# A change to a kernel

A Trainium2 kernel in raw Bass. Each change is traced through the code before it is run; then its result is given, and at the end why.

## The inputs

From the reference program:

~~~python
D_MODEL = 1024
BATCH = 1
SEQ = 256
DEPTH = 2
N_A = DEPTH // 2
N_B = DEPTH - N_A
N_DENSE = (DEPTH + 1) // 2
N_MOE = DEPTH // 2
GLA_HEADS = 4
GLA_DK = D_MODEL // 2 // GLA_HEADS
GLA_DV = D_MODEL // GLA_HEADS
GLA_QK = GLA_HEADS * GLA_DK
GLA_V = GLA_HEADS * GLA_DV
GLA_GATE_RANK = 16
GLA_GATE_NORM = 16.0
GLA_CHUNK = 64
GLA_IN = 2 * GLA_QK + GLA_V + GLA_GATE_RANK + GLA_V
SB_HEADS = 8
SB_HEAD_DIM = D_MODEL // SB_HEADS
SB_BLOCK = 128
FFN_DIM = 2816
N_EXPERTS = 8
TOP_K = 2
EXPERT_DIM = 3584
RMS_EPS = 1e-6
HEAD_DIM = 64
A_HEADS = 16
A_WIDTH = A_HEADS * HEAD_DIM
DILATED_PAIRS = ((128, 1), (512, 4), (2048, 16))
B_HEADS = D_MODEL // (2 * HEAD_DIM)
B_QK_WIDTH = 2 * B_HEADS * HEAD_DIM
B_V_DIM = 2 * HEAD_DIM
B_WIDTH = B_HEADS * B_V_DIM
IN_WIDTHS = (A_WIDTH, A_WIDTH, A_WIDTH, A_WIDTH,
             B_QK_WIDTH, B_QK_WIDTH, B_WIDTH, B_WIDTH,
             D_MODEL, D_MODEL)
IN_TOTAL = sum(IN_WIDTHS)
ROPE_THETA = 500000.0
ROPE_DIM = HEAD_DIM // 4
def setup_inputs(seed=0):
    out = dict(first_inputs(seed))
    for name, value in second_inputs(seed + 1).items():
        if name != "x":
            out[name + "_2"] = value
    return out
def setup_inputs(seed=0):
    import zlib
    import numpy as np
    out = dict(_drawn_inputs(seed))
    spreads = {}
    factors = {'norm_w_2': 3.996, 'lambda_k1_2': 3.127, 'subln_w_2': 8.0}
    for name, (base, spread) in spreads.items():
        noise = np.random.default_rng([zlib.crc32(name.encode()), seed]).standard_normal(out[name].shape)
        drawn = base * np.exp(spread * noise) if base else spread * noise
        out[name] = jnp.asarray(drawn.astype(out[name].dtype))
    for name, factor in factors.items():
        out[name] = (out[name] * factor).astype(out[name].dtype)
    return out
~~~

## The kernel

This version passes the check below. Parts that the changes do not touch are left out, as marked.

~~~python
import math
from contextlib import ExitStack, nullcontext
import concourse.bass as bass
from concourse import mybir
F32 = mybir.dt.float32
F32R = mybir.dt.float32r
I32 = mybir.dt.int32
ALU = mybir.AluOpType
ACT = mybir.ActivationFunctionType
AX = mybir.AxisListType.X
P = 128
D = 1024
S = 256
TT = S // P
KC = D // P
EPS = 1e-6
SUB_EPS = 1e-5
GLA_H, GLA_DK, GLA_DV, GLA_C, GLA_RANK = 4, 128, 256, 64, 16
GLA_QK, GLA_V = GLA_H * GLA_DK, GLA_H * GLA_DV
# ... lines 20 to 24 left out
FC = 256
# ... lines 26 to 28 left out
A_H, A_HD = 16, 64
B_H, B_HD = 8, 64
NEG = -1e30
SLOT = 4 * 512
SPLIT = 3
# ... lines 34 to 37 left out
G_ATTN0, G_FFN0, G_KV, G_ATTN1, G_FFN1, G_HY0, G_HY1 = (KC * i for i in range(7))
G_BGATE = 7 * KC
G_HEAD = G_BGATE + GLA_H
# ... lines 41 to 50 left out
def room(ctx, nc, name, shape, dt=F32):
    tensor = ctx.enter_context(nc.sbuf_tensor(name, shape, dt))
    rest = -(-(-math.prod(shape[1:]) // 8) * 32) % LINE
    if rest:
        ctx.enter_context(nc.sbuf_tensor(name + "_rest", [P, rest // 4], F32))
# ... lines 56 to 58 left out
        self.sem = ctx.enter_context(nc.semaphore(name))
# ... lines 60 to 66 left out
        self.of = {}
# ... lines 68 to 78 left out
class Stream:
    def __init__(self, nc, ctx, prefix, high, low):
        self.nc, self.ctx, self.prefix, self.high, self.low = nc, ctx, prefix, high, low
# ... lines 82 to 88 left out
        self.last = {}
# ... lines 90 to 95 left out
    def sem(self, slot):
        if slot not in self.landing:
            self.landing[slot] = self.ctx.enter_context(self.nc.semaphore(f"{self.prefix}landed_{slot}"))
# ... lines 99 to 107 left out
        self.last[name] = n
# ... lines 109 to 122 left out
    def round_tile(self, act, place, memory, landed, value, before):
# ... lines 124 to 126 left out
        self.nc.scalar.activation(self.high[:, place, FIRST], memory[:, FIRST], ACT.Copy).then_inc(self.rounded_first, 1)
        self.nc.scalar.activation(self.high[:, place, SECOND], memory[:, SECOND], ACT.Copy).then_inc(self.rounded, 1)
    def rest_of_tile(self, dve, place, memory, rounded):
        dve.wait_ge(self.rounded_first, rounded)
        self.nc.vector.tensor_tensor(self.low[:, place, FIRST], memory[:, FIRST], self.high[:, place, FIRST].bitcast(F32),
                                     ALU.subtract).then_inc(self.split_first, 1)
        dve.wait_ge(self.rounded, rounded)
        self.nc.vector.tensor_tensor(self.low[:, place, SECOND], memory[:, SECOND], self.high[:, place, SECOND].bitcast(F32),
                                     ALU.subtract).then_inc(self.split, 1)
# ... lines 136 to 152 left out
def build(nc, I, out, stop=None, cap=CAP):
    with ExitStack() as ctx:
        K = Core()
        K.nc, K.I, K.ctx, K.cap = nc, I, ctx, cap
        K.block = ctx.enter_context(nc.Block())
        def sb(name, shape, dt=F32):
            return room(ctx, nc, name, shape, dt)
        K.h = sb("h", [P, TT, D])
        K.xT = (sb("xT_high", [P, KC, S], F32R), sb("xT_low", [P, KC, S], F32R))
        K.xn = sb("xn", [P, TT, D])
        K.ring = sb("ring", [P, RING, SLOT])
        high, low = sb("w_high", [P, SPLIT, SLOT], F32R), sb("w_low", [P, SPLIT, SLOT], F32R)
        K.consts = sb("consts_sb", [P, N_CONST])
        K.gains = sb("gains_sb", [P, N_GAINS])
        K.stat, K.sums, K.sums2 = sb("stat", [P, 4, TT]), sb("sums", [P, 2, TT]), sb("sums_again", [P, 2, TT])
        K.rstd, K.rstd1 = sb("rstd", [P, TT]), sb("rstd_first", [P, TT])
        K.bank = [ctx.enter_context(nc.psum_tensor(f"bank{i}", [P, 512], F32)) for i in range(8)]
        K.W = Stream(nc, ctx, "w_", high, low)
        K.s_x0, K.s_x1, K.s_ident, K.s_consts, K.s_out = (ctx.enter_context(nc.semaphore(n)) for n in ("x_loaded_0", "x_loaded_1", "ident_loaded", "consts_loaded", "out_stored"))
        K.mm, K.evac_act, K.evac_dve = (Sem(nc, ctx, n) for n in ("matmul", "evac_act", "evac_dve"))
        K.norm = {n: Sem(nc, ctx, n) for n in ("sumsq", "var", "std", "rstd", "xT_psum", "xT_high", "xT_low", "rowed", "sumsq2", "chain_norm", "std2",
                                               "h_scaled", "scaled_first", "scaled")}
        K.norm["chain"] = K.norm["chain_norm"]
        K.wr = tuple(sb("route_w_" + n, [P, KC, N_EXPERTS], F32R) for n in ("high", "low"))
        K.s_wr_high, K.s_wr_low = (ctx.enter_context(nc.semaphore("route_w_" + n)) for n in ("rounded", "rest"))
        K.gains_twice = sb("gains_twice", [P, KC])
        K.s_twice = ctx.enter_context(nc.semaphore("gains_twice"))
# ... lines 180 to 186 stand in the diff
            "roped", "roped_b", "qk_turned", "q_out", "k_out", "score", "masked", "exp", "weights", "turned", "pT", "values", "silu",
            "first_out", "lam_dot", "lam_exp", "lam", "chain", "chain_b", "values_out", "squared", "head_var", "head_std", "yb", "sigmoid",
            "product", "merged", "ya"):
            K.sems[n] = Sem(nc, ctx, n)
        K.hy = K.sems
        K.const = lambda name: K.consts[:, C_AT[name][0]:C_AT[name][0] + C_AT[name][1]]
        K.ident = K.const("ident")
        K.slots = [(i, K.ring[:, i, :]) for i in range(RING)]
        before_hybrid = ctx.enter_context(ExitStack())
        wide = room(before_hybrid, nc, "ring_wide", [P, RING_WIDE - RING, SLOT], F32)
        K.slots_wide = K.slots + [(RING + i, wide[:, i, :]) for i in range(RING_WIDE - RING)]
# ... lines 198 to 210 left out
def load_inputs(K):
    with nullcontext(K.block) as block:
        @block.sync
        def _(sync):
            x = K.I["x"].rearrange("b (t p) d -> p (b t) d", p=P)
            sync.dma_start(K.h[:, :, 0:512], x[:, :, 0:512]).then_inc(K.s_x0, 16)
            sync.dma_start(K.ident, K.I["consts"][:, 0:P]).then_inc(K.s_ident, 16)
            sync.dma_start(K.gains[:], K.I["gains"]).then_inc(K.s_ident, 16)
# ... lines 219 to 225 stand in the diff
                    sync.dma_start(K.lam_in[:, layer, i, :], K.I[n][layer:layer + 1, :].partition_broadcast(P)).then_inc(K.s_rows, 16)
            sync.dma_start(K.w_router[:], K.I["moe_w_router"][0].rearrange("(k p) n -> p k n", p=P)).then_inc(K.s_router, 16)
def start_turn(K):
    turn = Turn(K, [(K.gains[:, G_ATTN0:G_ATTN0 + KC], K.xT)], ((4, 5), (6, 7)), lambda n, t: ((K.s_x1 if n else K.s_x0), 16))
    with nullcontext(K.block) as block:
# ... lines 231 to 241 left out
        def _(dve):
            dve.wait_ge(K.s_ident, 32)
            K.nc.vector.tensor_tensor(K.gains_twice[:], K.gains[:, G_LAST:G_LAST + KC], K.gains[:, G_HY0:G_HY0 + KC], ALU.mult).then_inc(K.s_twice, 1)
# ... lines 245 to 247 left out
def store(K, out):
    with nullcontext(K.block) as block:
        @block.sync
        def _(sync):
            dst = out.rearrange("b (t p) d -> p (b t) d", p=P)
            for n, t in ((0, 0), (0, 1), (1, 0), (1, 1)):
                cols = slice(512 * n, 512 * (n + 1))
                sync.wait_ge(K.norm["scaled" if t else "scaled_first"].sem, n + 1)
# ... lines 256 to 259 left out
def plan_proj(K, name, n, slots, head=False):
# ... lines 261 to 267 left out
def plan_weights(K):
    I, wide = K.I, K.slots_wide
    K.t_gla = plan_proj(K, "gla_in_tiles", 6, wide, True)
    K.t_gla_out = plan_proj(K, "gla_out_tiles", 2, wide)
    K.t_ffn = {u: K.W.plan(wide, tile_parts(I["ffn_tiles"][i])) for i, u in enumerate(step_order(FFN_STEPS))}
    sb_in = plan_proj(K, "sb_in_tiles", 6, wide, True)
    K.t_sb = [sb_in[:3], sb_in[3:]]
    K.t_sb_out = plan_proj(K, "sb_out_tiles", 2, wide)
def wait_all(eng, waits):
    for sem, n in waits:
        eng.wait_ge(sem, n)
def wait_projected_before(K, eng, beside):
    eng.wait_ge(K.evac_act.sem, beside.act_before)
    eng.wait_ge(K.evac_dve.sem, beside.dve_before)
class Turn:
    def __init__(self, K, targets, banks, ready):
        self.K, self.targets, self.banks, self.ready, self.nt = K, targets, banks, ready, len(targets)
# ... lines 285 to 295 left out
    def scaled(self, eng):
        self.wait(eng, "rstd", 1)
    def pe(self, pe, n):
        K = self.K
# ... lines 300 to 305 left out
    def gain(self, j, n, c):
        return self.targets[j][0][:, 4 * n + c:4 * n + c + 1]
    def act(self, act, n):
        K = self.K
        for j, (_, dst) in enumerate(self.targets):
            for t in range(TT):
# ... lines 312 to 315 left out
                for c in range(4):
                    last = K.nc.scalar.activation(self.piece(dst[0], n, t, c), K.bank[self.banks[n][t]][:, c * P:(c + 1) * P], ACT.Copy,
                                                  scale=self.gain(j, n, c))
                last.then_inc(K.norm["xT_high"].sem, 1)
    def dve(self, dve, n):
        K = self.K
# ... lines 322 to 330 left out
        K = self.K
# ... lines 332 to 343 left out
        self.K.nc.vector.scalar_tensor_tensor(out=self.K.stat[:, 0, :], in0=self.K.sums[:, 0, :], scalar=EPS * D, in1=self.K.sums[:, 1, :],
                                              op0=ALU.add, op1=ALU.add).then_inc(self.K.norm["var"].sem, 1)
# ... lines 346 to 350 left out
        self.K.nc.vector.reciprocal(self.K.rstd[:], self.K.stat[:, 1, :]).then_inc(self.K.norm["rstd"].sem, 1)
class LastNorm(Turn):
    def __init__(self, K, ready, row):
        self.row = row
        Turn.__init__(self, K, [], (), ready)
        for name, n in (("rowed", 3), ("scaled_first", 2), ("scaled", 2)):
            sem = K.norm[name]
            self.base[name] = sem.base
    def times_row(self, dve, n, ts=range(TT)):
        K = self.K
        for t in ts:
            self.wait(dve, "sumsq", 2 * n + t + 1)
            cols = slice(512 * n, 512 * (n + 1))
            K.nc.vector.tensor_tensor(K.h[:, t, cols], K.h[:, t, cols], self.row[:, cols], ALU.mult).then_inc(K.norm["rowed"].sem, 1)
    def total(self, dve):
        self.times_row(dve, 1, (0,))
        Turn.total(self, dve)
    def scale_first(self, act):
        K = self.K
        for n in range(2):
            self.wait(act, "rowed", 2 * n + 1)
            cols = slice(512 * n, 512 * (n + 1))
            K.nc.scalar.activation(K.h[:, 0, cols], K.h[:, 0, cols], ACT.Copy, scale=K.rstd[:, 0:1]).then_inc(K.norm["scaled_first"].sem, 1)
    def scale_second(self, dve):
        K = self.K
        self.wait(dve, "rowed", 2)
        K.nc.vector.tensor_scalar(K.h[:, 1, 0:512], K.h[:, 1, 0:512], K.rstd[:, 1:2], None, ALU.mult).then_inc(K.norm["scaled"].sem, 1)
        K.nc.vector.scalar_tensor_tensor(out=K.h[:, 1, 512:D], in0=K.h[:, 1, 512:D], scalar=K.rstd[:, 1:2], in1=self.row[:, 512:D],
                                         op0=ALU.mult, op1=ALU.mult).then_inc(K.norm["scaled"].sem, 1)
# ... lines 380 to 382 left out
        self.row, self.two = row, {}
# ... lines 384 to 388 left out
        K = self.K
# ... lines 390 to 395 left out
        K = self.K
# ... lines 397 to 401 left out
        K, n = self.K, 0
# ... lines 403 to 418 left out
        K = self.K
# ... lines 420 to 422 left out
        K.nc.vector.tensor_tensor(K.rstd[:], K.stat[:, 3, :], K.rstd1[:], ALU.mult).then_inc(K.norm["rstd"].sem, 1)
# ... lines 424 to 436 left out
        K = self.K
# ... lines 438 to 444 left out
def project(K, blocks, lhs, dst=None, head=None, tail=None, lhs_ready=(), target=lambda j: 0):
# ... lines 446 to 450 left out
    add = dst is None
# ... lines 452 to 534 left out
        last = matmul3(nc, bank[:], tuple(x[:, kk, t * P:(t + 1) * P] for x in lhs), W.operand(place, slice(k * 512, (k + 1) * 512)),
                       start=(kk == 0), stop=(kk == KC - 1))
    return last
def transposes(nc, K, bank, srcs, width=P):
    for j, src in enumerate(srcs):
        last = nc.tensor.transpose(bank[:, j * width:(j + 1) * width], src, K.ident)
    return last
def gla(K, turn):
    nc, W = K.nc, K.W
    with ExitStack() as ctx:
        def sb(name, shape):
            return room(ctx, nc, name, shape, F32)
        def sem(name):
            return K.ctx.enter_context(nc.semaphore(name))
        U = sb("gla_u", [P, TT, 2 * GLA_QK + 2 * GLA_V])
# ... lines 550 to 566 left out
        rows = sb("gla_rstd_rows", [GLA_RANK, S])
# ... lines 568 to 579 left out
        gained = [U[:, i // 2, 512 * (i % 2):512 * (i % 2 + 1)].rearrange("p (k n) -> p k n", k=4) for i in range(4)]
        flat = lambda x: x[:].rearrange("p h s -> p (h s)")
        B = K.bank
# ... lines 583 to 587 left out
        with nullcontext(K.block) as block:
# ... lines 589 to 592 left out
            def _(pe):
# ... lines 594 to 604 left out
                for bank, src in ((0, q), (1, q), (2, k), (3, k)):
                    hh = 2 * (bank % 2)
# ... lines 607 to 625 left out
                for n, banks in ((0, (0, 1)), (1, (2, 3)), (2, (4, 7))):
                    t, rows = n // 2, slice((n % 2) * GLA_C, (n % 2 + 1) * GLA_C)
# ... lines 628 to 633 left out
                for t in range(TT):
                    for hd in range(GLA_H):
                        o = pair(B[2 * t + hd // 2])[:, hd % 2, :]
                        last = nc.tensor.matmul(o, aT[:, t, hd, :], v(t, hd), start=True, stop=True, skip_group_check=True)
                        for half in range(2):
                            n = 2 * t + half
                            if n:
                                rows = slice(half * GLA_C, (half + 1) * GLA_C)
# ... lines 642 to 692 left out
            def _(dve):
# ... lines 694 to 777 left out
                gain = K.gains[:, G_HEAD:G_HEAD + 2].unsqueeze(2).broadcast_to([P, 2, P])
# ... lines 779 to 791 left out
        project(K, K.t_gla_out, K.xT, tail=turn, lhs_ready=[(ev["merged"], 4)])
    return turn
def ffn(K, head):
    nc, W, B = K.nc, K.W, K.bank
# ... lines 796 to 798 left out
    with ExitStack() as ctx:
        sg = room(ctx, nc, "ffn_silu", [P, 2, TT, FC], F32)
        hid = room(ctx, nc, "ffn_hidden", [P, 2, TT, FC], F32)
        hT = [room(ctx, nc, "ffn_hiddenT_" + n, [P, 2, 2, S], F32R) for n in ("high", "low")]
        s_gu, s_silu, s_hid, s_tp, s_high, s_hT, s_down, s_added = (K.ctx.enter_context(nc.semaphore("ffn_" + n)) for n in
                                                   ("gu0", "silu", "hidden", "hiddenT_psum", "hiddenT_rounded", "hiddenT", "down", "added"))
        tail = Turn(K, [(K.gains[:, G_KV:G_KV + KC], K.xT), (K.gains[:, G_ATTN1:G_ATTN1 + KC], K.xq)], ((4, 5), (6, 7)),
                    lambda n, t: (s_added, 2 * n + t + 1))
        with nullcontext(K.block) as block:
# ... lines 808 to 892 left out
            def _(dve):
# ... lines 894 to 897 left out
                def add(n, t):
# ... lines 899 to 936 left out
def stick_breaking(K, head):
    nc, B, W = K.nc, K.bank, K.W
    W3 = 3 * P
    with ExitStack() as ctx:
        def sb(name, shape):
            return room(ctx, nc, name, shape, F32)
        def sem(name):
            return K.ctx.enter_context(nc.semaphore("sb_" + name))
# ... lines 945 to 966 left out
        with nullcontext(K.block) as block:
# ... lines 968 to 1019 left out
            def _(act):
                def turn(i):
                    act.wait_ge(e["turned"], e.at("turned", 2 * i + 1))
                    nc.scalar.activation(qT[:, 2 * i:2 * i + 2, :].rearrange("p h s -> p (h s)"), B[5][:], ACT.Copy).then_inc(e["q_out"], 1)
                def score(i):
                    for g in range(2):
# ... lines 1026 to 1028 left out
                        nc.scalar.activation(la[:, i % 2, g, :], B[g][:, 0:W3], ACT.Abs, scale=SC).then_inc(e["abs"], 1)
                    act.wait_ge(e["abs"], e.at("abs", 2 * i + 2))
                    nc.scalar.activation(flat(la, i), flat(la, i), ACT.Exp, scale=-1.0).then_inc(e["expn"], 1)
# ... lines 1032 to 1036 left out
                def values(i):
                    act.wait_ge(e["values"], e.at("values", i + 1))
                    nc.scalar.activation(oT[0][:, 2 * i:2 * i + 2, :].rearrange("p h s -> p (h s)"), B[4][:], ACT.Copy).then_inc(e["oT_high"], 1)
# ... lines 1040 to 1042 left out
            def _(dve):
# ... lines 1044 to 1046 left out
                def score(i):
# ... lines 1048 to 1055 left out
                    nc.vector.scalar_tensor_tensor(out=flat(keep, i), in0=flat(keep, i), scalar=-1.0, in1=flat(la, i),
                                                   op0=ALU.mult, op1=ALU.subtract).then_inc(e["keep"], 1)
# ... lines 1058 to 1063 left out
                    for g in range(2):
                        nc.vector.scalar_tensor_tensor(out=beta[:, i % 2, g, :], in0=B[g][:, 0:W3], scalar=SC, in1=keep[:, i % 2, g, :],
                                                       op0=ALU.mult, op1=ALU.add).then_inc(e["beta"], 1)
                def stay(i):
                    dve.wait_ge(e["beta"], e.at("beta", 2 * i + 2))
                    for g in range(2):
                        dve.wait_ge(e["stay"], e.at("stay", 2 * i + g + 1))
                        nc.vector.tensor_tensor(beta[:, i % 2, g, :], beta[:, i % 2, g, :], B[2 + g][:, 0:W3], ALU.add).then_inc(e["logw"], 1)
                    dve.wait_ge(e["exp"], e.at("exp", i + 1))
                    nc.vector.tensor_tensor(mw[:, i % 2, :, :], beta[:, i % 2, :, :], mask2, ALU.mult).then_inc(e["weights"], 1)
                def values(i):
                    dve.wait_ge(e["oT_high"], e.at("oT_high", i + 1))
                    high, low = (x[:, 2 * i:2 * i + 2, :].rearrange("p h s -> p (h s)") for x in oT)
                    nc.vector.tensor_tensor(low, B[4][:], high.bitcast(F32), ALU.subtract).then_inc(e["oT"], 1)
# ... lines 1078 to 1081 left out
        tail = Turn(K, [(K.gains[:, G_FFN1:G_FFN1 + KC], K.xT)], ((4, 5), (6, 7)), added(K))
        with nullcontext(K.block) as block:
            @block.scalar
            def _(act):
                act.wait_ge(K.s_router, 16)
                nc.scalar.activation(K.wr[0][:], K.w_router[:], ACT.Copy).then_inc(K.s_wr_high, 1)
            @block.vector
            def _(dve):
                dve.wait_ge(K.s_wr_high, 1)
                nc.vector.tensor_tensor(K.wr[1][:], K.w_router[:], K.wr[0][:].bitcast(F32), ALU.subtract).then_inc(K.s_wr_low, 1)
        project(K, K.t_sb_out, oT, tail=tail, lhs_ready=[(e["oT"], e.at("oT", 4))])
    return tail
def expert_tile(K, e, u):
# ... lines 1095 to 1104 stand in the diff
        self.start = start
SCATTERED = ((2, 0, 0), (7, 1, 0), (3, 0, 1), (6, 1, 1))
def moe(K, head):
    nc, W, B = K.nc, K.W, K.bank
    E, N = N_EXPERTS, MOE_STEPS
    order = step_order(N)
    PER = len(order)
    number = {u: i for i, u in enumerate(order)}
    assert PER % MOE_RING == 0 and PER % SPLIT == 0
    with ExitStack() as ctx:
        def sb(name, shape, dt=F32):
            return room(ctx, nc, "moe_" + name, shape, dt)
        extra = sb("ring", [P, MOE_RING - RING_WIDE, SLOT])
        slots = K.slots_wide + [(RING_WIDE + i, extra[:, i, :]) for i in range(MOE_RING - RING_WIDE)]
        first = len(W.tiles)
        W.slot = 0
        for u in order:
            W.plan(slots, tile_parts(expert_tile(K, 0, number[u])))
        run0 = W.tiles[first:]
        per_slot = {}
        for kind, c in order:
            name = run0[number[kind, c]][1]
            per_slot[name] = per_slot.get(name, 0) + 16
        with nullcontext(K.block) as block:
            @block.sync
            def _(sync):
                sync.wait_ge(W.used, K.t_sb_out[0] + 1)
                W.issue(sync, W.cursor["dve"])
        posm = sb("slot_of", [P, TT, E + 1])
        gate = sb("gate", [P, TT, E + 1])
        table = sb("table", [1, 2 * E + 1], I32)
# ... lines 1136 to 1142 stand in the diff
        hT = (sb("hiddenT_high", [P, 2, 2 * P], F32R), sb("hiddenT_low", [P, 2, 2 * P], F32R))
        y = sb("y", [P, D])
        route(K, posm, gate, table, head)
        G = ExpertSems(nc, K.ctx, "moe_", W, first, lambda u, n: (W.landing[run0[u][1]], n * per_slot[run0[u][1]] + run0[u][2]), 1)
        def make_sel(dve, G, e, slot_numbers):
            for t in range(TT):
                nc.vector.tensor_scalar(sel[:, t, :], slot_numbers, posm[:, t, bass.ds(e, 1)], None, ALU.is_equal)
                ins = nc.vector.tensor_scalar(gsel[:, t, :], slot_numbers, posm[:, t, bass.ds(e, 1)], gate[:, t, bass.ds(e, 1)], ALU.is_equal, ALU.mult)
            ins.then_inc(G.sel, 1)
        def gather(pe, G, n):
            pe.wait_ge(G.sel, n + 1)
            pe.wait_ge(K.s_xn, TT)
            for k in range(KC):
                for t in range(TT):
                    last = nc.tensor.matmul(B[2 + k // 4][:, (k % 4) * P:(k % 4 + 1) * P], K.xn[:, t, k * P:(k + 1) * P], sel[:, t, :],
                                            start=(t == 0), stop=(t == TT - 1))
                if k % 4 == 3:
# ... lines 1160 to 1176 stand in the diff
            for b, t, half in SCATTERED:
                nc.tensor.matmul(B[b][:], gselT[:, t * P:(t + 1) * P], y[:, half * 512:(half + 1) * 512], start=True, stop=True).then_inc(G.sc, 1)
        def scattered(dve, G, m):
            for i, (b, t, half) in enumerate(SCATTERED):
                dve.wait_ge(G.sc, 4 * m + i + 1)
                hv = K.h[:, t, half * 512:(half + 1) * 512]
                nc.vector.tensor_tensor(hv, B[b][:], hv, ALU.add).then_inc(G.add, 1)
# ... lines 1184 to 1189 left out
        def pe_run(pe, G, n, first_step, late):
            F = G.stream
            def gate_up(c, half):
                at = G.first + number["guB" if half else "guA", c]
                if half == 0 and c == 0:
                    pe.wait_ge(G.xg, 2 * n + 2)
                elif half == 0 and c >= 2:
                    pe.wait_ge(G.hid, n * N + c - 1)
# ... lines 1198 to 1204 left out
            def turn(c):
                pe.wait_ge(G.hid, n * N + c + 1)
                transposes(nc, K, B[6][:, (c % 2) * S:(c % 2 + 1) * S], [hid[:, c % 2, f * P:(f + 1) * P] for f in range(2)]).then_inc(G.tp, 1)
            def down(c):
                at = G.first + number["dn", c]
                pe.wait_ge(G.hT, n * N + c + 1)
# ... lines 1211 to 1217 left out
            for c in range(N):
# ... lines 1219 to 1228 left out
                if c == 2:
                    if G.start:
                        pe.wait_ge(G.add, 4 * n + 4)
                    transposes(nc, K, B[7], [gsel[:, t, :] for t in range(TT)]).then_inc(G.gps, 1)
            turn(N - 1)
            down(N - 1)
        def act_run(act, G, n, last_tile, late):
# ... lines 1236 to 1240 left out
            def turned(c):
                act.wait_ge(G.tp, n * N + c + 1)
                if c >= 2:
                    act.wait_ge(G.stream.used, used("dn", c - 2))
                nc.scalar.activation(hT[0][:, c % 2, :], B[6][:, (c % 2) * S:(c % 2 + 1) * S], ACT.Copy).then_inc(G.hh, 1)
            for c in range(N):
# ... lines 1247 to 1250 left out
                if c >= 2:
                    act.wait_ge(G.hid, n * N + c - 1)
                nc.scalar.activation(sg[:, c % 2, :], B[4 + c % 2][:, 0:FC], ACT.Silu).then_inc(G.silu, 1)
# ... lines 1254 to 1262 left out
            nc.scalar.activation(y[:, 0:512], B[0][:], ACT.Copy).then_inc(G.ya, 1)
            split(number["dn", N - 1])
        def dve_run(dve, G, n, last_tile, first_step, third_step, late):
# ... lines 1266 to 1268 left out
            def turned(c):
                dve.wait_ge(G.hh, n * N + c + 1)
                nc.vector.tensor_tensor(hT[1][:, c % 2, :], B[6][:, (c % 2) * S:(c % 2 + 1) * S], hT[0][:, c % 2, :].bitcast(F32),
                                        ALU.subtract).then_inc(G.hT, 1)
            for c in range(N):
# ... lines 1274 to 1278 left out
                dve.wait_ge(G.silu, n * N + c + 1)
                if c >= 2:
                    dve.wait_ge(G.tp, n * N + c - 1)
                nc.vector.tensor_tensor(hid[:, c % 2, :], sg[:, c % 2, :], B[4 + c % 2][:, FC:2 * FC], ALU.mult).then_inc(G.hid, 1)
# ... lines 1283 to 1288 left out
                if c == 2:
                    dve.wait_ge(G.gps, n + 1)
# ... lines 1291 to 1293 left out
            nc.vector.tensor_copy(y[:, 512:], B[1][:]).then_inc(G.yv, 1)
# ... lines 1295 to 1297 left out
        with nullcontext(K.block) as block:
            @block.sync
            def _(sync):
                def load(at, e, tiles):
                    for kind, c in tiles:
                        u = number[kind, c]
# ... lines 1304 to 1309 stand in the diff
            @block.tensor
            def _(pe):
                gather(pe, G, 0)
                with pe.Fori(0, E) as e:
# ... lines 1314 to 1323 left out
            def _(dve):
                make_sel(dve, G, 0, slot_numbers[:, 0:P])
                nc.vector.memset(y[:, 0:512], 0.0).then_inc(G.ya, 1)
                nc.vector.memset(y[:, 512:], 0.0).then_inc(G.yv, 1)
# ... lines 1328 to 1334 left out
        for name, n in per_slot.items():
            W.landed[name] += n * (E - 1)
        for u in order[:SPLIT]:
            W.landed[run0[number[u]][1]] += 16
        W.tiles += [None] * (PER * (E - 1) + SPLIT)
# ... lines 1340 to 1346 stand in the diff
def moe_overflow(K, ctx, table, order, number, slots, run0, make_sel, gather, gathered_act, gathered_dve, scatter, scattered,
                 round_tile, rest_of_tile, pe_run, act_run, dve_run):
    nc, E, PER = K.nc, N_EXPERTS, len(order)
    F = Stream(nc, K.ctx, "over_", K.W.high, K.W.low)
# ... lines 1351 to 1356 left out
    finished = K.ctx.enter_context(nc.semaphore("over_finished"))
    left = K.ctx.enter_context(nc.semaphore("over_left"))
    G = ExpertSems(nc, K.ctx, "over_", F, 0, lambda u, n: (F.landing[run0[u][1]], n * per_slot[run0[u][1]] + landed[u]), 0)
# ... lines 1360 to 1367 left out
    with nullcontext(K.block) as block:
# ... lines 1369 to 1398 left out
        def _(dve):
            def body(e, n):
# ... lines 1401 to 1403 left out
                gathered_dve(dve, G, n)
                dve_run(dve, G, n, PER, lambda: None, lambda: None, lambda: None)
                scattered(dve, G, n)
                dve.wait_ge(G.add, 4 * n + 4)
                dve.sem_inc(finished, 1)
            each(dve, body)
def route(K, posm, gate, table, head):
    nc, B, E = K.nc, K.bank, N_EXPERTS
    with ExitStack() as ctx:
        def sb(name, shape):
            return room(ctx, nc, "route_" + name, shape, F32)
        lg = sb("logits", [P, TT, E])
        ahead = sb("ahead", [P, TT, E, E])
        tie = sb("tie", [P, TT, E, E])
        rank = sb("rank", [P, TT, E])
        ch = sb("chosen", [P, TT, E])
# ... lines 1420 to 1422 left out
        s_mm, s_ch, s_d, s_ex, s_xn, v = (K.ctx.enter_context(nc.semaphore("route_" + n)) for n in
                                         ("matmuls", "chosen", "shifted", "exp", "rows", "chain"))
        K.s_xn = s_xn
        with nullcontext(K.block) as block:
# ... lines 1427 to 1430 left out
            def _(pe):
                pe.wait_ge(K.s_wr_low, 1)
                head.pe(pe, 1)
                for t in range(TT):
                    for k in range(KC):
                        if k % 4 == 0:
                            head.operand(pe, k // 4, t)
                        last = matmul3(nc, B[0][:, t * E:(t + 1) * E], tuple(x[:, k, t * P:(t + 1) * P] for x in K.xT),
                                       tuple(w[:, k, :] for w in K.wr), start=(k == 0), stop=(k == KC - 1))
# ... lines 1440 to 1446 left out
                last.then_inc(s_mm, 1)
            @block.scalar
            def _(act):
# ... lines 1450 to 1458 stand in the diff
            @block.vector
            def _(dve):
                n = 0
# ... lines 1462 to 1466 left out
                head.dve(dve, 1)
                head.total(dve)
                head.dve_rest(dve)
# ... lines 1470 to 1475 stand in the diff
                K.W.prepare(dve, "dve", K.W.ahead())
                other = lg[:].unsqueeze(2).broadcast_to([P, TT, E, E])
                own = lg[:].unsqueeze(3).broadcast_to([P, TT, E, E])
                before = K.const("before").rearrange("p (e f) -> p e f", e=E).unsqueeze(1).broadcast_to([P, TT, E, E])
# ... lines 1480 to 1482 left out
                then(nc.vector.tensor_tensor(ahead[:], ahead[:], tie[:], ALU.add))
# ... lines 1484 to 1486 left out
                nc.vector.tensor_tensor(ex[:], lg[:], st[:, 0, :].unsqueeze(2).broadcast_to([P, TT, E]), ALU.subtract).then_inc(s_d, 1)
# ... lines 1488 to 1507 left out
    K.t_before_a, K.t_beside_a, K.t_beside_b = blocks[:a], blocks[a:b], blocks[b:]
    for n in range(12):
        K.W.plan(K.slots, tile_parts(K.I[f"hy{layer}_tiles"][40 + n]))
class Beside:
    def __init__(self, K, blocks, dst, banks, lhs=None):
        self.K, self.first, self.n, self.dst, self.banks = K, K.W.taken, len(blocks), dst, banks
# ... lines 1514 to 1518 left out
        K, W, j, half = self.K, self.K.W, v // 2, v % 2
# ... lines 1520 to 1527 left out
    def act(self, act, v):
        K, j = self.K, v // 2
        if v % 2:
            act.wait_ge(K.mm.sem, K.mm.at(j + 1))
            K.nc.scalar.activation(self.dst(j, 0), self.banks[0][:], ACT.Copy, scale=K.rstd[:, 0:1]).then_inc(K.evac_act.sem, 1)
        K.W.prepare(act, "act", self.first + v + 1 + SPLIT)
    def dve(self, dve, v):
        K, j = self.K, v // 2
        if v % 2:
            dve.wait_ge(K.W.used, self.first + v + 1)
            K.nc.vector.tensor_scalar(self.dst(j, 1), self.banks[1][:], K.rstd[:, 1:2], None, ALU.mult).then_inc(K.evac_dve.sem, 1)
        K.W.prepare(dve, "dve", self.first + v + 1 + SPLIT)
    def close(self):
        for sem in (self.K.mm, self.K.evac_act, self.K.evac_dve):
# ... lines 1542 to 1552 left out
def hybrid(K, layer, head):
    nc, B, W = K.nc, K.bank, K.W
# ... lines 1555 to 1559 left out
    if layer == 0:
        K.W.slot = 0
        plan_hybrid(K, 0)
        with nullcontext(K.block) as block:
# ... lines 1564 to 1569 left out
            @block.scalar
            def _(act):
                act.wait_ge(K.s_twice, 1)
                head.act(act, 0)
# ... lines 1574 to 1580 stand in the diff
        attention = ctx.enter_context(ExitStack())
        def sb(name, shape, dt=F32, ctx=attention):
            return room(ctx, nc, f"hy{layer}_{name}", shape, dt)
        U = sb("u", [P, TT, 8 * D], ctx=ctx)
        lam = sb("lam", [P, 8], ctx=ctx)
        hs = sb("headstat", [P, 4, TT * B_H], ctx=ctx)
        kT, qT = sb("kT", [P, KC, S]), sb("qT", [P, KC, S])
# ... lines 1588 to 1598 left out
        E = K.hy
# ... lines 1600 to 1614 left out
        def take_q(act, dst, g, n, bank):
            wait(act, "qk_turned", 2 * n + 1)
            nc.scalar.activation(dst(2, 2 * g), B[bank][:], ACT.Copy).then_inc(E["q_out"].sem, 1)
# ... lines 1618 to 1625 left out
        project(K, K.t_before_a, K.xT, section(BEFORE_A), head=head)
# ... lines 1627 to 1633 left out
        with nullcontext(K.block) as block:
# ... lines 1635 to 1688 left out
            def _(act):
                def exp(h):
                    for t, cols in PARTS:
                        wait(act, "masked", 2 * h + t + 1)
                        nc.scalar.activation(sc[:, h % 2, 0, cols], sc[:, h % 2, 0, cols], ACT.Exp, bias=nm[:, h % 2, 0, t:t + 1],
                                             scale=-1.0).then_inc(E["exp"].sem, 1)
# ... lines 1695 to 1712 left out
                        nc.scalar.activation(sec(ZA), sec(ZA), ACT.Silu).then_inc(E["silu"].sem, 1)
# ... lines 1714 to 1718 left out
            def _(dve):
# ... lines 1720 to 1723 left out
                def mask(h):
# ... lines 1725 to 1727 left out
                    for t, cols in PARTS:
                        nc.vector.tensor_tensor_reduce(out=sc[:, h % 2, 0, cols], in0=B[0][:, cols], in1=K.const("dilneg")[:, cols],
                                                       scale=-(A_HD ** -0.5), scalar=3e38, op0=ALU.add, op1=ALU.min,
                                                       accum_out=nm[:, h % 2, 0, t:t + 1]).then_inc(E["masked"].sem, 1)
                def weigh(h):
                    if h >= 2:
                        wait(dve, "turned", h - 1)
                    for t, cols in PARTS:
                        wait(dve, "exp", 2 * h + t + 1)
                        ins = nc.vector.tensor_tensor_reduce(out=pc[:, h % 2, cols], in0=sc[:, h % 2, 0, cols], in1=K.const("dilcount")[:, cols],
                                                             scale=1.0, scalar=0.0, op0=ALU.mult, op1=ALU.add, accum_out=den[:, t, h:h + 1])
# ... lines 1739 to 1755 left out
                        nc.vector.tensor_tensor(y, y, sec(ZA)[:, t, 512 * g:512 * (g + 1)], ALU.mult).then_inc(E["ya"].sem, 1)
# ... lines 1757 to 1806 left out
        with nullcontext(K.block) as block:
# ... lines 1808 to 1842 left out
            def _(act):
                def exp(h):
                    for m in range(2):
                        for t, cols in PARTS:
                            wait(act, "masked", 4 * h + 2 * m + t + 1)
                            nc.scalar.activation(sc[:, h % 2, m, cols], sc[:, h % 2, m, cols], ACT.Exp, bias=nm[:, h % 2, m, t:t + 1],
                                                 scale=-1.0, accum_out=den2[:, h % 2, m, t:t + 1]).then_inc(E["exp"].sem, 1)
                def out(h):
# ... lines 1851 to 1853 left out
                    nc.scalar.activation(pT[:, h % 2, :], B[2][:, 0:W3], ACT.Copy).then_inc(E["pT"].sem, 1)
# ... lines 1855 to 1872 left out
            def _(dve):
# ... lines 1874 to 1877 left out
                def mask(h):
                    if h >= 2:
                        wait(dve, "weights", h - 1)
                    for m in range(2):
                        wait(dve, "score", 2 * h + m + 1)
                        for t, cols in PARTS:
                            nc.vector.tensor_tensor_reduce(out=sc[:, h % 2, m, cols], in0=B[m][:, cols], in1=K.const("causal")[:, cols],
                                                           scale=-(B_HD ** -0.5), scalar=3e38, op0=ALU.add, op1=ALU.min,
# ... lines 1886 to 1915 left out
        ya, yb = (tuple(sb(f"{y}_{half}", [P, KC, S], F32R, ctx) for half in ("high", "low")) for y in ("yaT", "ybT"))
        merged, gate_a, gate_b = sec(QA), sec(VA), sec(ZA)
        flat = lambda b: b[:].rearrange("p (k n) -> p k n", k=4)
        cols = lambda x, j: x[:, 4 * (j % 2):4 * (j % 2) + 4, (j // 2) * P:(j // 2 + 1) * P]
        if layer == 0:
# ... lines 1921 to 1927 stand in the diff
                 ("out", 0, 0), ("out", 1, 0), ("out", 0, 1), ("out", 1, 1)]
        number = {u: v for v, u in enumerate(tiles)}
        ends = [u[:2] for u in tiles if u[2] == 1]
        W.taken += len(tiles)
        with nullcontext(K.block) as block:
# ... lines 1933 to 1936 left out
            def _(pe):
# ... lines 1938 to 1950 left out
                wait(pe, "ya", 0)
# ... lines 1952 to 1983 left out
            def _(act):
                def high(dst, j, bank, n, **scale):
                    wait(act, "turned", n)
                    nc.scalar.activation(cols(dst[0], j), flat(B[bank]), ACT.Copy, **scale).then_inc(E["q_out"].sem, 1)
# ... lines 1988 to 1991 left out
                nc.scalar.activation(sec(ZB), sec(ZB), ACT.Silu).then_inc(E["silu"].sem, 1)
# ... lines 1993 to 2015 left out
            def _(dve):
# ... lines 2017 to 2020 left out
                def low(dst, j, bank, n):
# ... lines 2022 to 2043 left out
                for v, (name, n, half) in enumerate(tiles):
# ... lines 2045 to 2068 left out
                    if v == 1:
                        wait(dve, "lam", 1)
                        for j in range(4):
                            wait(dve, "q_out", j + 5)
                            nc.vector.scalar_tensor_tensor(out=cols(yb[1], j), in0=flat(B[j]), scalar=lam[:, 5:6],
                                                           in1=cols(yb[0], j).bitcast(F32), op0=ALU.mult, op1=ALU.subtract).then_inc(E["k_out"].sem, 1)
# ... lines 2075 to 2092 left out
def step_tiles(w_gate, w_up, w_down, n):
    import numpy as np
    out = []
    for kind, c in step_order(n):
        if kind == "dn":
            t = np.asarray(w_down)[c * FC:(c + 1) * FC].reshape(2, P, D).transpose(1, 0, 2)
        else:
            rows, cols = slice(*((0, 512) if kind == "guA" else (512, 1024))), slice(c * FC, (c + 1) * FC)
# ... lines 2101 to 2103 left out
def weight_tiles(inputs):
    import numpy as np
    I, q = inputs, GLA_QK
# ... lines 2107 to 2120 left out
    arrays = {name: np.stack(t) for name, t in tiles.items()}
# ... lines 2122 to 2126 left out
def constants():
# ... lines 2128 to 2140 left out
    tab["dilneg"] = np.where(count > 0, 0.0, NEG)
    inv = np.float32(1.0) / np.float32(500000.0) ** (np.arange(0, 16, 2, dtype=np.float32) / np.float32(16))
    ang = np.arange(S, dtype=np.float32)[:, None] * inv[None, :]
    lay = lambda a: a.reshape(TT, P, 8).transpose(1, 0, 2).reshape(P, 16)
    tab["cos"], tab["sin"] = lay(np.cos(ang)), lay(np.sin(ang))
    e = np.arange(8)
    tab["before"] = np.broadcast_to((e[None, :] < e[:, None]).reshape(1, 64), (P, 64))
    consts = np.ascontiguousarray(np.concatenate([f(tab[n]) for n, _ in _CONST], 1))
    reset = f(np.arange(GLA_H * S) % GLA_C != 0).reshape(1, -1)
    return consts, reset
def kernel(**inputs):
    import numpy as np
    import concourse.bacc as bacc
# ... lines 2154 to 2160 stand in the diff
        inputs["attn_norm"][0], inputs["ffn_norm"][0], inputs["kv_norm"], inputs["attn_norm"][1], inputs["ffn_norm"][1],
        inputs["norm_w_2"][0], inputs["norm_w_2"][1], inputs["gla_b_gate"][0], inputs["gla_head_norm"][0],
        inputs["subln_w_2"][0], inputs["subln_w_2"][1], inputs["final_norm"])], 1))
    arrays["consts"], arrays["reset"] = constants()
    arrays.update(weight_tiles(inputs))
    aps = {n: nc.dram_tensor("in_" + n, a.shape, F32, kind="ExternalInput").ap() for n, a in arrays.items()}
    out = nc.dram_tensor("out", (1, S, D), F32, kind="ExternalOutput").ap()
    build(nc, aps, out, stop=STOP, cap=CAP)
    r = run(nc, [{"in_" + n: a for n, a in arrays.items()}], core_ids=[0])
    return r.results[0]["out"]
STOP = None
~~~

## The check

Each version is built for the chip and then run in the instruction-level simulator with its race detector on. The run must end, and the outputs must be finite and agree with the reference within bounds. A version can fail by a data race, a semaphore race, a deadlock, NaN or inf, wrong values, a read of memory that it has not written, or a refusal by the build. The simulator fills memory that was never written with NaN and refuses most reads of bytes that still belong to an earlier tile. The race detector takes semaphore waits and drains, with what follows from them, as order. Queue order serves between TensorE's matmuls and transposes, except in the row-tile case below; on another engine it does not order a compute instruction's write after an earlier compute instruction's read, whatever the distance. It also counts as data races, when nothing orders them, two engines on one PSUM bank and 32-partition quadrant, reads included; two matmuls from different row tiles of one tiling mode into one bank and quadrant; and two Pool instructions in which different Q7 cores both read or both write the same 16 partitions, the cores being counted from each operand's start partition. A wait on an engine's compute instruction covers its earlier compute instructions. Most reads of SBUF or PSUM bytes last written under another tensor's name are refused, padding included.

## Change 1, to the kernel above

~~~diff
--- before.py
+++ after.py
@@ -180,7 +180,7 @@
         K.w_router = sb("w_router", [P, KC, N_EXPERTS])
         K.s_router = ctx.enter_context(nc.semaphore("moe_router_loaded"))
         K.s_rows = ctx.enter_context(nc.semaphore("rows_loaded"))
-        K.rows = {n: sb("row_" + n, [P, D]) for n in ("final_norm", "final_norm_w_2")}
+        K.row_of_norm, K.row_last = sb("row_of_norm", [P, D]), sb("row_last", [P, D])
         K.lam_in = sb("lam_in", [P, 2, 4, B_HD])
         K.sems = {}
         for n in (
@@ -219,7 +219,7 @@
             sync.dma_start(K.h[:, :, 512:D], x[:, :, 512:D]).then_inc(K.s_x1, 16)
             K.W.issue(sync, 0)
             sync.dma_start(K.consts[:, P:], K.I["consts"][:, P:]).then_inc(K.s_consts, 16)
-            for n, row in K.rows.items():
+            for n, row in (("ffn_norm_1", K.row_of_norm), ("final_norm_w_2", K.row_last)):
                 sync.dma_start(row[:], K.I[n].partition_broadcast(P)).then_inc(K.s_rows, 16)
             for layer in range(2):
                 for i, n in enumerate(("lambda_q1_2", "lambda_k1_2", "lambda_q2_2", "lambda_k2_2")):
@@ -1095,10 +1095,10 @@
     return K.I["moe_tiles"][bass.ds(e, 1), u].rearrange("e p n -> (e p) n")
 class ExpertSems:
     def __init__(self, nc, ctx, prefix, stream, first, value, start):
-        (self.sel, self.gath, self.xt, self.xh, self.xg, self.silu, self.hid, self.tp, self.hh, self.hT, self.ya, self.yv, self.gps,
+        (self.sel, self.gath, self.xh, self.xg, self.silu, self.hid, self.tp, self.hh, self.hT, self.ya, self.yv, self.gps,
          self.gst, self.sc, self.add) = (
             ctx.enter_context(nc.semaphore(prefix + n)) for n in
-            ("chosen", "gathered", "gained", "x_rounded", "x", "silu", "hidden", "hiddenT_psum", "hiddenT_rounded", "hiddenT", "y_act",
+            ("chosen", "gathered", "x_rounded", "x", "silu", "hidden", "hiddenT_psum", "hiddenT_rounded", "hiddenT", "y_act",
              "y_dve", "gateT_psum", "gateT", "scattered", "added"))
         self.stream, self.first = stream, first
         self.value = value
@@ -1136,7 +1136,6 @@
         sel = sb("sel", [P, TT, P])
         gsel = sb("gsel", [P, TT, P])
         gselT = sb("gselT", [P, S])
-        xt = sb("x_gained", [P, KC, P])
         xg = (sb("x_high", [P, KC, P], F32R), sb("x_low", [P, KC, P], F32R))
         sg = sb("silu", [P, 2, FC])
         hid = sb("hidden", [P, 2, FC])
@@ -1160,17 +1159,13 @@
                     last.then_inc(G.gath, 1)
         def gathered_act(act, G, n):
             for g in range(2):
-                act.wait_ge(G.xt, 2 * n + g + 1)
-                nc.scalar.activation(xg[0][:, 4 * g:4 * g + 4, :], xt[:, 4 * g:4 * g + 4, :], ACT.Copy).then_inc(G.xh, 1)
+                act.wait_ge(G.gath, 2 * n + g + 1)
+                nc.scalar.activation(xg[0][:, 4 * g:4 * g + 4, :].rearrange("p k n -> p (k n)"), B[2 + g][:], ACT.Copy).then_inc(G.xh, 1)
         def gathered_dve(dve, G, n):
             for g in range(2):
-                dve.wait_ge(G.gath, 2 * n + g + 1)
-                gain = K.gains[:, G_FFN1 + 4 * g:G_FFN1 + 4 * g + 4].unsqueeze(2).broadcast_to([P, 4, P])
-                nc.vector.tensor_tensor(xt[:, 4 * g:4 * g + 4, :], B[2 + g][:].rearrange("p (k n) -> p k n", k=4), gain, ALU.mult).then_inc(G.xt, 1)
-            for g in range(2):
                 dve.wait_ge(G.xh, 2 * n + g + 1)
-                nc.vector.tensor_tensor(xg[1][:, 4 * g:4 * g + 4, :], xt[:, 4 * g:4 * g + 4, :], xg[0][:, 4 * g:4 * g + 4, :].bitcast(F32),
-                                        ALU.subtract).then_inc(G.xg, 1)
+                high, low = (x[:, 4 * g:4 * g + 4, :].rearrange("p k n -> p (k n)") for x in xg)
+                nc.vector.tensor_tensor(low, B[2 + g][:], high.bitcast(F32), ALU.subtract).then_inc(G.xg, 1)
         def scatter(pe, G, m):
             for s_ in (G.ya, G.yv, G.gst):
                 pe.wait_ge(s_, m + 1)
@@ -1304,6 +1299,8 @@
                         sync.wait_ge(W.split, e * PER + (first + u - MOE_RING + 1))
                         sync.dma_start(run0[u][0], expert_tile(K, at, u)).then_inc(W.landing[run0[u][1]], 16)
                 W.issue(sync, first + PER)
+                sync.wait_ge(K.s_xn, TT)
+                sync.dma_start(K.row_of_norm[:], K.I["final_norm"].partition_broadcast(P)).then_inc(K.s_rows, 16)
                 with sync.Fori(1, E) as e:
                     load(e, e, order)
                 load(0, E, order[:SPLIT])
@@ -1340,7 +1337,7 @@
         W.taken = W.issued = W.cursor["act"] = W.cursor["dve"] = len(W.tiles)
         for name in per_slot:
             W.last[name] = len(W.tiles) - 1
-        tail = TurnTwice(K, [(K.gains_twice, K.xT)], ((4, 5), (6, 7)), lambda n, t: (G.add, 4 * E + 2 * n + t + 1), K.rows["final_norm"])
+        tail = TurnTwice(K, [(K.gains_twice, K.xT)], ((4, 5), (6, 7)), lambda n, t: (G.add, 4 * E + 2 * n + t + 1), K.row_of_norm)
         moe_overflow(K, ctx, table, order, number, slots, run0, lambda dve, G, e: make_sel(dve, G, e, slot_numbers[:, P:2 * P]),
                      gather, gathered_act, gathered_dve, scatter, scattered, round_tile, rest_of_tile, pe_run, act_run, dve_run)
     return tail
@@ -1450,9 +1447,6 @@
                 head.act(act, 1)
                 head.squares(act, 1)
                 head.act_rest(act)
-                head.scaled(act)
-                for t in range(TT):
-                    nc.scalar.activation(K.xn[:, t, :], K.h[:, t, :], ACT.Copy, scale=K.rstd[:, t:t + 1]).then_inc(s_xn, 1)
                 K.W.prepare(act, "act", K.W.ahead())
                 act.wait_ge(s_d, 1)
                 nc.scalar.activation(ex[:], ex[:], ACT.Exp).then_inc(s_ex, 1)
@@ -1470,6 +1464,10 @@
                 nc.vector.memset(posm[:], 0.0)
                 then(nc.vector.memset(gate[:], 0.0))
                 head.scaled(dve)
+                dve.wait_ge(K.s_rows, 160)
+                for t in range(TT):
+                    nc.vector.scalar_tensor_tensor(out=K.xn[:, t, :], in0=K.h[:, t, :], scalar=K.rstd[:, t:t + 1], in1=K.row_of_norm[:],
+                                                   op0=ALU.mult, op1=ALU.mult).then_inc(s_xn, 1)
                 dve.wait_ge(s_mm, 1)
                 then(nc.vector.tensor_tensor(lg[:], B[0][:, 0:TT * E].rearrange("p (t e) -> p t e", t=TT),
                                              K.rstd[:].unsqueeze(2).broadcast_to([P, TT, E]), ALU.mult))
@@ -1574,7 +1572,7 @@
                 head.squares(act, 0)
             @block.vector
             def _(dve):
-                dve.wait_ge(K.s_rows, 160)
+                dve.wait_ge(K.s_rows, 176)
                 dve.wait_ge(K.s_twice, 1)
                 head.dve(dve, 0)
     with ExitStack() as ctx:
@@ -1921,7 +1919,7 @@
             plan_hybrid(K, 1)
             tail = Turn(K, [(K.gains[:, G_HY0 + KC:G_HY0 + 2 * KC], K.xT)], ((0, 1), (4, 5)), lambda n, t: (K.evac_dve.sem, turned_base + 2 * n + t + 1))
         else:
-            last = LastNorm(K, lambda n, t: (K.evac_dve.sem, turned_base + 2 * n + t + 1), K.rows["final_norm_w_2"])
+            last = LastNorm(K, lambda n, t: (K.evac_dve.sem, turned_base + 2 * n + t + 1), K.row_last)
         turned_base = K.evac_dve.base
         first = W.taken
         tiles = [("pa", 0, 0), ("pa", 0, 1), ("pa", 1, 0), ("pa", 1, 1), ("pb", 0, 0), ("pb", 0, 1), ("pb", 1, 0), ("pb", 1, 1),
@@ -2154,7 +2152,8 @@
     from concourse.bass_utils import run_bass_kernel_spmd as run
     nc = bacc.Bacc("TRN2", target_bir_lowering=False, num_devices=1, dynamic_dma_scratch_size=2048)
     arrays = {n: np.ascontiguousarray(inputs[n]) for n in INPUTS}
-    for n in ("final_norm", "final_norm_w_2"):
+    arrays["ffn_norm_1"] = np.ascontiguousarray(np.asarray(inputs["ffn_norm"])[1])
+    for n in ("final_norm", "final_norm_w_2", "ffn_norm_1"):
         arrays[n] = arrays[n].reshape(1, D)
     chunks = lambda a: np.asarray(a).reshape(-1, P).T
     arrays["gains"] = np.ascontiguousarray(np.concatenate([chunks(a) for a in (
~~~

### Trace

1. Hunks, in order.
- `build`: `K.rows` becomes `K.row_of_norm` and `K.row_last`, each [P, D] fp32.
- `load_inputs`: the two row DMAs load `ffn_norm_1` and `final_norm_w_2`, 16 each on `s_rows`.
- `ExpertSems`: `xt` and its name "gained" go.
- `moe`: buffer `x_gained`, [P, KC, P], goes.
- `gathered_act`/`gathered_dve`: ACT copies banks 2 and 3 into `xg[0]` after `G.gath`; DVE subtracts from the same banks after `G.xh`.
- `moe` sync: waits `s_xn` ≥ 2, then loads `final_norm` over `row_of_norm`, +16 on `s_rows`.
- `TurnTwice` takes `row_of_norm`.
- `route`: writing `K.xn` moves from ACT to DVE with the gain folded in, after `s_rows` ≥ 160.
- `hybrid`: DVE waits 176 in place of 160; `LastNorm` takes `row_last`.
- `kernel`: adds the array `ffn_norm_1`.

2. Names and inputs. Is `ffn_norm_1` a DRAM tensor of the right shape? It is put into `arrays` and reshaped to (1, D), and both `aps` and the run dictionary are formed from `arrays`. Its values are `ffn_norm[1]`, which is also the fifth entry of `gains`, at `G_FFN1` = 4·KC. The gain is the same vector as before. `ExpertSems` originally had 16 attributes and 16 names; each loses one, at the matching third place, leaving 15 and 15. No printed line still names `K.rows`, `xt` or `G.xt`. SBUF falls by 4 KiB per partition.

3. `s_rows` counts. `load_inputs` issues two rows plus 2·4 lambda DMAs: 10·16 = 160. The Trainium skill warns that DMAs sharing a semaphore can fill one another's counts, so that only the total is reliable. Here 160 is the total of everything issued so far, because the eleventh DMA is issued only after sync sees `s_xn` ≥ 2. Both of those increments come from DVE instructions placed after its wait for 160. Hence the 160 cannot be met by the wrong DMA. The later wait for 176 is again a full total.

4. Overwriting `row_of_norm`. Can the `final_norm` DMA land while a `scalar_tensor_tensor` still reads the row? Each of the two increments `s_xn` on completion and sync waits for both, so the read precedes the write. The first DMA's write precedes the second's through 160, DVE, `s_xn` and sync. The `TurnTwice` reads sit behind `dve.wait_ge(K.s_rows, 176)` before `head.dve(dve, 0)`. The body of `TurnTwice` is left out; multiplying by a row that varies along the free axis appears on DVE in the printed sister class. `row_last` is covered by the same DVE wait.

5. Does the sync wait deadlock? It stands after `W.issue(sync, first + PER)`, which needs expert 0 to progress. DVE reaches `s_xn` in `route`, before any expert, needing only the head norm and the 160 already under way from the start. Nothing there waits for sync's later DMAs. Hybrid's 176 needs sync to pass a point that does not depend on hybrid.

6. The new `xn` write on DVE. `K.rstd` is written by DVE's `reciprocal`, and `head.scaled(dve)` waits for that `rstd` increment, closing the same-engine read after write. `K.h` is covered through `head.total`, since the sums depend on ACT squares that waited for `h` to be ready. If ACT's squares use `xn` as scratch (the lines are left out), the sums consumed by `total` order those writes before `rstd`. Operands are all SBUF from partition 0, with `rstd[:, t:t+1]` as [P, 1]; legal.

7. Same-engine write after read on `h`: DVE now reads `K.h` here, and `scattered` later writes `K.h` on DVE. Queue order does not serve. But `gather` waits `s_xn` ≥ TT, later PE scatters follow it, and `scattered` waits `G.sc`; the chain passes through PE and orders them. `rstd`'s next writer lies after the `G.add` waits.

8. ACT loses `head.scaled(act)`. Its next work is `K.W.prepare`, with its own landing and use waits, then `s_d`, incremented by DVE after the rstd part. Later overwrites of `stat` by ACT are thus still behind DVE's reads.

9. Gather for n = 0. PE fills bank 2 (k = 0..3), `gath` = 1, then bank 3, `gath` = 2. ACT waits 1 and reads bank 2, `xh` = 1; DVE waits 1 and reads bank 2 while ACT may read bank 3. ACT and DVE never share a bank, because DVE's wait for `xh` follows ACT's completion. PE has left bank 2 by then. The outputs are [P, 512] against [P, 512], one PSUM input each; the same rearrange and bitcast form appears in `stick_breaking`.

10. Reuse of `xg`. For n = 4, ACT writes `xg[0]` after `gath` = 9. PE's gather for 4 follows the expert 3 matmuls, which waited `xg` ≥ 8, so PE reads and DVE's earlier read are both covered. DVE writes `xg[1]` after `xh`, itself after `gath`. DVE's dropped `gath` wait is implied by `xh` ≥ 2n+2, so `make_sel` rewriting `sel` stays ordered.

11. Reuse of banks 2 and 3. Formerly only the DVE multiply read them; now ACT and a later DVE subtract do. Does PE's next write wait for both? In `pe_run` the wait `G.xg` ≥ 2n+2 covers DVE, and through `xh` ACT. The last scatter, m = E = 8, waits `ya`, `yv`, `gst` ≥ 9. `yv` is the DVE copy near the end of `dve_run`; it covers the subtracts if the `late` step comes before it. The call of `late` is in left-out lines. PE's own `late` can only be within its loop or before the closing `turn`/`down`, which suggests the same place on DVE. The multiply and subtract were in one function, so the position does not change. This is the one spot that cannot be fully confirmed.

12. ACT's old wait on `xt` also brought DVE order. Is it needed for `sg` at c = 0? PE waited `hid` for the previous `turn(N - 1)`, and silu waits for later PE output. `hT[0]` waits `tp`, after PE's `hT` waits. Both hold without `xt`.

13. Values: (h·rstd)·w gathered by one-hot columns equals gathering h·rstd and then multiplying by w, up to fp32 rounding; high plus low still rebuilds the product. The router uses `xT` and is unaffected.

14. Weighing: no fault found. The riskiest access is DVE's subtract reading banks 2 and 3 ahead of PE's reuse, closed in the loop by `pe.wait_ge(G.xg, 2 * n + 2)` and at the end, most likely, by `yv`. The forecast is that it passes.

Verdict before the run: it passes the check (chance of passing: 88 in 100).

### Result

The version passed the check. It also gave the right result on a Trainium2 chip.

## Why change 1 passed

A near version failed with a data race:

~~~text
RaceCondition: Single-core race (core 0)
READ(sb_xq_high) without proper synchronization with prior op WRITE(moe_row) that updates moe_row_loaded to 16, but this READ only waited on moe_row_loaded >= 0. The prior op is SDMA packets on HWDGE queue of SP (qSPDynamicHW) engines 0,1,2,3,4,5,6,7,8,9,10,11,12,13,14,15 (#84 on engine 0).
Prior Instruction I-3712 :  SP DMACopy wait:S[w_used]>=62 out=[dt.float32@moe_row_set:[[1024, 128], [1, 1024]]] in=[dt.float32@in_ffn_norm_1_set:[[0, 128], [1, 1024]]] queue=qSPDynamicHW mode=Copy oob_is_err=True cce_op=AluOpType.bypass single_packet=False ant_dge_precooked=True  update:S[moe_row_loaded]+=16
[cut]
~~~

From that version to this one (the hunks that bear on the fault; 4 others are left out):

~~~diff
--- before.py
+++ after.py
@@ -181,5 +181,5 @@
         K.s_router = ctx.enter_context(nc.semaphore("moe_router_loaded"))
         K.s_rows = ctx.enter_context(nc.semaphore("rows_loaded"))
-        K.rows = {n: sb("row_" + n, [P, D]) for n in ("final_norm", "final_norm_w_2")}
+        K.row_of_norm, K.row_last = sb("row_of_norm", [P, D]), sb("row_last", [P, D])
         K.lam_in = sb("lam_in", [P, 2, 4, B_HD])
         K.sems = {}
@@ -220,5 +220,5 @@
             K.W.issue(sync, 0)
             sync.dma_start(K.consts[:, P:], K.I["consts"][:, P:]).then_inc(K.s_consts, 16)
-            for n, row in K.rows.items():
+            for n, row in (("ffn_norm_1", K.row_of_norm), ("final_norm_w_2", K.row_last)):
                 sync.dma_start(row[:], K.I[n].partition_broadcast(P)).then_inc(K.s_rows, 16)
             for layer in range(2):
@@ -1116,6 +1116,4 @@
             return room(ctx, nc, "moe_" + name, shape, dt)
         extra = sb("ring", [P, MOE_RING - RING_WIDE, SLOT])
-        row = sb("row", [P, D])
-        s_row = K.ctx.enter_context(nc.semaphore("moe_row_loaded"))
         slots = K.slots_wide + [(RING_WIDE + i, extra[:, i, :]) for i in range(MOE_RING - RING_WIDE)]
         first = len(W.tiles)
@@ -1132,5 +1130,4 @@
             def _(sync):
                 sync.wait_ge(W.used, K.t_sb_out[0] + 1)
-                sync.dma_start(row[:], K.I["ffn_norm_1"].partition_broadcast(P)).then_inc(s_row, 16)
                 W.issue(sync, W.cursor["dve"])
         posm = sb("slot_of", [P, TT, E + 1])
@@ -1303,4 +1300,6 @@
                         sync.dma_start(run0[u][0], expert_tile(K, at, u)).then_inc(W.landing[run0[u][1]], 16)
                 W.issue(sync, first + PER)
+                sync.wait_ge(K.s_xn, TT)
+                sync.dma_start(K.row_of_norm[:], K.I["final_norm"].partition_broadcast(P)).then_inc(K.s_rows, 16)
                 with sync.Fori(1, E) as e:
                     load(e, e, order)
@@ -1466,7 +1465,7 @@
                 then(nc.vector.memset(gate[:], 0.0))
                 head.scaled(dve)
-                dve.wait_ge(s_row, 16)
+                dve.wait_ge(K.s_rows, 160)
                 for t in range(TT):
-                    nc.vector.scalar_tensor_tensor(out=K.xn[:, t, :], in0=K.h[:, t, :], scalar=K.rstd[:, t:t + 1], in1=row[:],
+                    nc.vector.scalar_tensor_tensor(out=K.xn[:, t, :], in0=K.h[:, t, :], scalar=K.rstd[:, t:t + 1], in1=K.row_of_norm[:],
                                                    op0=ALU.mult, op1=ALU.mult).then_inc(s_xn, 1)
                 dve.wait_ge(s_mm, 1)
@@ -1574,5 +1573,5 @@
             @block.vector
             def _(dve):
-                dve.wait_ge(K.s_rows, 160)
+                dve.wait_ge(K.s_rows, 176)
                 dve.wait_ge(K.s_twice, 1)
                 head.dve(dve, 0)
~~~

The easiest thing to break was the home and refilling of the gain row that DVE now needs in `route`. The near version allocated `row = sb("row", [P, D])` inside `moe` and started its DMA once `sync.wait_ge(W.used, K.t_sb_out[0] + 1)` held, printed as `S[w_used]>=62`. The message pairs that DMA's `WRITE(moe_row)`, I-3712, with a `READ(sb_xq_high)` that had waited only for `moe_row_loaded >= 0`. So the row took bytes of an earlier tensor, and nothing ordered the two accesses. The reading instruction is cut off; likely it belongs to the stick-breaking part.

The passing version allocates `K.row_of_norm` in `build`, outside any reused scope, and fills it in `load_inputs`. DVE waits for `K.s_rows` ≥ 160: two rows and eight lambda DMAs at 16 each. The one reuse of those bytes is the `final_norm` DMA, held by `sync.wait_ge(K.s_xn, TT)` until both DVE reads have finished. Hybrid's DVE then waits for 176, the full total of eleven.

The deciding rule comes from the check and the message: a DMA write and another engine's read of its bytes must be ordered by semaphore waits or drains, with what follows from them. The Trainium skill's DMA page adds that only the full increment shows that the data landed, and 160 and 176 are full totals.

The trace in hindsight. The forecast was right. Steps 3 and 4 decided it, by ordering the first load, the two reads and the refill of the row. Step 11 is false in "Formerly only the DVE multiply read them": `scattered` on DVE also reads banks 2 and 3, through `(2, 0, 0)` and `(3, 0, 1)` in `SCATTERED`. Step 11 also guessed the place of `late`; the pass settles for the simulator that banks 2 and 3 were reused in order. Steps 4, 6 and 7 leaned on left-out code for `TurnTwice`, the squares and the next writer of `rstd`. The trace never asked which older tensor's bytes the row might share, the near version's fault, nor followed the overflow gathers.

To carry over. When a DMA-filled row is added or reused, check whose bytes its allocation scope gives it, and that the DMA waits for those bytes' last readers, not merely for some progress of the weight stream.
